# A change to a kernel

A Trainium2 kernel in raw Bass. Each change is traced through the code before it is run; then its result is given, and at the end why.

## The inputs

From the reference program:

~~~python
D_MODEL = 2048
BATCH = 1
SEQ = 256
DEPTH = 1
POOL_WINDOWS = (2, 4, 8, 16)
POOL_GROUP = D_MODEL // 8
POOL_WIDTH = POOL_GROUP * len(POOL_WINDOWS)
ATTN_HEADS = 16
ATTN_KV_HEADS = 4
ATTN_HEAD_DIM = 64
ATTN_WINDOW = 128
ATTN_BLOCK = 128
Q_WIDTH = ATTN_HEADS * ATTN_HEAD_DIM
KV_WIDTH = ATTN_KV_HEADS * ATTN_HEAD_DIM
RET_HEADS = 4
RET_KEY_DIM = 256
RET_VALUE_DIM = 512
RET_CHUNK = 128
RQK_WIDTH = RET_HEADS * RET_KEY_DIM
RV_WIDTH = RET_HEADS * RET_VALUE_DIM
FFN_HIDDEN = 5632
RMS_EPS = 1e-6
N_BRANCHES = 3
IN_SPLITS = (POOL_WIDTH, Q_WIDTH, KV_WIDTH, KV_WIDTH, RQK_WIDTH, RQK_WIDTH, RV_WIDTH, RV_WIDTH)
IN_WIDTH = int(sum(IN_SPLITS))
IN_OFFSETS = tuple(int(o) for o in np.cumsum(IN_SPLITS)[:-1])
kernel_name = "hybrid_gated_pool_swa_retention_macaron"
_drawn_inputs = setup_inputs
def setup_inputs(seed: int = 0) -> dict:
    key = jax.random.key(seed)
    ks = jax.random.split(key, 32)
    f32 = jnp.float32
    def dense(k, shape, fan_in):
        return jax.random.normal(k, shape, f32) * (fan_in ** -0.5)
    def gain(k, shape):
        return 1.0 + 0.05 * jax.random.normal(k, shape, f32)
    L, D, F = DEPTH, D_MODEL, FFN_HIDDEN
    return {
        "x": jax.random.normal(ks[0], (BATCH, SEQ, D), f32),
        "ffn1_pre": gain(ks[1], (L, D)),
        "ffn1_up": dense(ks[2], (L, D, 2 * F), D),
        "ffn1_down": dense(ks[3], (L, F, D), F),
        "ffn1_post": gain(ks[4], (L, D)),
        "mix_pre": gain(ks[5], (L, D)),
        "w_in": dense(ks[6], (L, D, IN_WIDTH), D),
        "pool_w": dense(ks[7], (L, len(POOL_WINDOWS), POOL_GROUP, POOL_GROUP), POOL_GROUP),
        "pool_scale": gain(ks[8], (L, POOL_WIDTH)),
        "attn_sinks": jax.random.normal(ks[9], (L, ATTN_HEADS), f32),
        "ret_norm": gain(ks[10], (L, RV_WIDTH)),
        "w_pool_out": dense(ks[11], (L, POOL_WIDTH, D), POOL_WIDTH),
        "w_attn_out": dense(ks[12], (L, Q_WIDTH, D), Q_WIDTH),
        "w_ret_out": dense(ks[13], (L, RV_WIDTH, D), RV_WIDTH),
        "w_gate": dense(ks[14], (L, D, N_BRANCHES * D), D),
        "w_out": dense(ks[15], (L, D, D), D),
        "mix_post": gain(ks[16], (L, D)),
        "ffn2_pre": gain(ks[17], (L, D)),
        "ffn2_up": dense(ks[18], (L, D, 2 * F), D),
        "ffn2_down": dense(ks[19], (L, F, D), F),
        "ffn2_post": gain(ks[20], (L, D)),
    }
def setup_inputs(seed=0):
    import zlib
    import numpy as np
    out = dict(_drawn_inputs(seed))
    spreads = {}
    factors = {'ret_norm': 3.008, 'ffn2_post': 3.634, 'pool_scale': 3.216, 'attn_sinks': 2.86}
    for name, (base, spread) in spreads.items():
        noise = np.random.default_rng([zlib.crc32(name.encode()), seed]).standard_normal(out[name].shape)
        drawn = base * np.exp(spread * noise) if base else spread * noise
        out[name] = __import__('jax').numpy.asarray(drawn.astype(out[name].dtype))
    for name, factor in factors.items():
        out[name] = (out[name] * factor).astype(out[name].dtype)
    return out
~~~

## The kernel

This version passes the check below. Parts that the changes do not touch are left out, as marked.

~~~python
import concourse.bass as bass
from concourse import mybir
from contextlib import ExitStack
P = 128
D = 2048
SEQ = 256
MT = SEQ // P
FFN = 5632
STRIP = 512
CH = D // STRIP
SLOTS = 4
KG = 2
# ... lines 13 to 26 left out
NUP = FFN // STRIP
SECTIONS = [("up0", NUP, 2 * GD, 2), ("down0", CH // 2, 2 * GF, 2),
            ("kv", 1, GD, 1), ("heads", KVH, 4 * GD, 4), ("merge", CH, 4 * GD + 2 * GH, 6), ("out", CH // 2, 2 * GD, 2),
            ("up1", NUP, 2 * GD, 2), ("down1", CH // 2, 2 * GF, 2)]
# ... lines 31 to 74 left out
def hybrid_trunk(nc, t, out):
# ... lines 76 to 88 left out
    with ctx:
        place = {"at": 16512}
        def sb(name, shape, dt, at=None):
            size = 4
            for n in shape[1:]:
                size *= n
            if at is None:
                at = place["at"]
                place["at"] += -(-size // 32) * 32
            return nc.alloc_sbuf_tensor_at(name, shape, dt, offset=at)
# ... lines 99 to 102 left out
        w_raw = sb("w_raw", [P, SLOTS, KG * STRIP], f32)
        w_hi = sb("w_hi", [P, SLOTS, KG * STRIP], f32r)
        w_lo = sb("w_lo", [P, SLOTS, KG * STRIP], f32r)
        tmp_at = place["at"]
        gate_sb = sb("gate_sb", [P, MT, STRIP], f32)
        hid_sb = sb("hid_sb", [P, MT, STRIP], f32)
        junk = sb("junk", [P, D], f32, at=tmp_at)
        ident = sb("ident", [P, P], f32)
        dist = sb("dist", [P, 2 * P], f32)
        pre_gain = sb("pre_gain", [P, 3, KD], f32)
        ret_gain = sb("ret_gain", [P, KD], f32)
        pool_gain = sb("pool_gain", [P, KD // 2], f32)
        neg_slope = sb("neg_slope", [P, HEADS], f32)
        sink = sb("sink", [P, HEADS], f32)
        neg_sink = sb("neg_sink", [P, HEADS], f32)
        sq_pre = sb("sq_pre", [P, MT], f32)
        sq_strip = sb("sq_strip", [P, 2, MT], f32)
        sq_post = sb("sq_post", [P, 3, MT], f32)
        sq_o = sb("sq_o", [P, MT], f32)
        mean_sq = sb("mean_sq", [P, 7, MT], f32)
        rs_pre = sb("rs_pre", [P, 3, MT], f32)
# ... lines 124 to 129 stand in the diff
        den = sb("den", [P, QPK], f32)
        rden = sb("rden", [P, QPK], f32)
        r = place["at"]
        act_hi = sb("act_hi", [P, KF, SEQ], f32r, at=r)
        act_lo = sb("act_lo", [P, KF, SEQ], f32r, at=r + 4 * KF * SEQ)
        post_gain = sb("post_gain", [P, D], f32, at=r + 8 * KF * SEQ)
        assert r + 8 * KF * SEQ + 4 * D <= nc.sbuf_usable_end
        y_ffn = sb("y_ffn", [P, KD, SEQ], f32, at=x_at)
        place["at"] = r
        retT_hi = sb("retT_hi", [P, KD, SEQ], f32r)
        retT_lo = sb("retT_lo", [P, KD, SEQ], f32r)
        attT_hi = sb("attT_hi", [P, KD // 2, SEQ], f32r)
        attT_lo = sb("attT_lo", [P, KD // 2, SEQ], f32r)
# ... lines 143 to 152 left out
        o_junk = sb("o_junk", [P, STRIP], f32, at=s_at)
# ... lines 154 to 162 left out
        merged = sb("merged", [P, CH, MT, STRIP], f32, at=m_at)
        y_mix = sb("y_mix", [P, KD, SEQ], f32, at=m_at)
        assert m_at + 4 * CH * MT * STRIP <= r + 8 * KF * SEQ
        ys = [y_ffn, y_mix, y_ffn]
        acc = [[ctx.enter_context(nc.psum_tensor(f"acc{q}{m}", [P, STRIP], f32)) for m in range(MT)] for q in range(2)]
        bank = [ctx.enter_context(nc.psum_tensor(f"bank{b}", [P, STRIP], f32)) for b in range(4)]
# ... lines 169 to 185 left out
        out_landed = sem("out_landed")
        setup_done = sem("setup_done")
# ... lines 188 to 191 left out
        y_ready = sem("y_ready")
        y_scaled = sem("y_scaled")
        h_ready = sem("h_ready")
# ... lines 195 to 225 left out
        def wait_strip(eng, sec, i, n):
            eng.wait_ge(w_used, group(sec, i, n) + 1 + SLOTS)
        def wait_strip_read(eng, sec, i, k):
            eng.wait_ge(acc_read[pair_of(sec, k)], strip_in_pair(sec, i, k) + 2)
        def wait_filled(eng, piece, b, n=0):
            eng.wait_ge(filled[b], use(piece, b, n) + 1)
        def wait_read(eng, piece, b, n=0):
            eng.wait_ge(read[b], use(piece, b, n) + 2)
        def wait_rounded(eng, piece, b, n=0):
            eng.wait_ge(rounded[b], use(piece, b, n, SPLITS) + 1)
        def chunk_bank(name, c, m):
            j = MT * c + m if name == "x0" else CH * m + c
            return j % 4, j // 4
        def tile(x, k, m):
            return x[:, k:k + 4, m * P:(m + 1) * P]
        def y_of(y, c, m):
# ... lines 242 to 248 stand in the diff
                eng.wait_ge(h_ready, MT * sum(DVE_CHUNKS[:blk]) + m * on_dve + c + 1)
            else:
                eng.wait_ge(h_ready_pool, MT * sum(CH - d for d in DVE_CHUNKS[:blk]) + m * (CH - on_dve) + c - on_dve + 1)
        MEAN = {"pre0": 0, "post0": 1, "pre1": 3, "o": 4, "post1": 4 + KVH, "pre2": 6 + KVH, "post2": 7 + KVH}
        MEAN_ROW = {"pre0": 0, "post0": 1, "pre1": 2, "o": 3, "post1": 4, "pre2": 5, "post2": 6}
        AHEAD = {"down0": 0, "merge": CH // 2, "out": CH // 2 + CH, "down1": CH + CH}
        SQUARES, at = {}, 0
        for name, sets in (("pre0", 1), ("down0", CH), ("pre1", 1), ("out", CH), ("pre2", 1), ("down1", CH)):
# ... lines 257 to 266 stand in the diff
                s = n % SLOTS
                sp.wait_ge(w_split, group(sec, i, n) + 1)
                sp.dma_start(slot(s), src).then_inc(w_landed[s], 16)
            def slot(s):
                return w_raw[:, s, :].rearrange("p (kk n) -> p kk n", kk=KG)
            def load_two_blocks(sec, i, n, src0, src1):
                s, half = n % SLOTS, STRIP // 2
                sp.wait_ge(w_split, group(sec, i, n) + 1)
                sp.dma_start(slot(s)[:, :, 0:half], src0).then_inc(w_landed[s], 16)
                sp.dma_start(slot(s)[:, :, half:], src1).then_inc(block1_landed[s], 16)
            def up_loads(f):
                with sp.Fori(0, NUP) as i:
                    for n in range(2 * GD):
                        col = i * STRIP + (n // GD) * FFN
                        load(f"up{f}", i, n, up[f][n % GD][:, :, ds(col, STRIP)])
                        if f == 0 and n in (1, 3):
                            with sp.If(i < 1):
                                for c in ((1,) if n == 1 else (2, 3)):
                                    load_x(c)
            def down_loads(f):
                with sp.Fori(0, CH // 2) as i:
                    for n in range(2 * GF):
                        load(f"down{f}", i, n, down[f][n % GF][:, :, ds((2 * i + n // GF) * STRIP, STRIP)])
# ... lines 290 to 295 stand in the diff
            for n in range(GD):
                load("kv", 0, n, w_in[n][:, :, OFF_K:OFF_K + STRIP])
            with sp.Fori(0, KVH) as g:
                for n in range(4 * GD):
                    strip, k = n // GD, n % GD
                    if strip < 2:
                        off = OFF_XP if strip == 0 else OFF_RQ
                        load_two_blocks("heads", g, n, w_in[k][:, :, ds(g * PG + off, PG)],
                                        w_in[k][:, :, ds(g * PG + (off + KVH * PG), PG)])
                    else:
                        off = OFF_RV if strip == 2 else OFF_RG
                        load("heads", g, n, w_in[k][:, :, ds(g * RVD + off, STRIP)])
            with sp.Fori(0, CH) as c:
                n = 0
                for br in range(3):
                    for k in range(GD):
                        load("merge", c, n, w_gate[k][:, :, ds(c * STRIP + br * D, STRIP)])
                        n += 1
                    for k in range(GD if br == 2 else GH):
                        load("merge", c, n, w_branch[br][k][:, :, ds(c * STRIP, STRIP)])
                        n += 1
            with sp.Fori(0, CH // 2) as i:
                for n in range(2 * GD):
                    load("out", i, n, w_out[n % GD][:, :, ds((2 * i + n // GD) * STRIP, STRIP)])
# ... lines 320 to 327 stand in the diff
            def per_k_tile(v):
                return v.rearrange("(k p) -> p k", p=P)
            def on_all(v, n):
                return v.rearrange("(a n) -> a n", a=1).broadcast_to([P, n])
            ctx.enter_context(nc.allow_non_contiguous_dma(reason="a few KB of gains, one element for each partition"))
            pool.dma_start(pre_gain[:, 0, :], per_k_tile(t["ffn1_pre"][0])).then_inc(gain0_landed, 16)
            pool.memset(minus_half[:, :], -0.5).then_inc(setup_done, 1)
            pool.wait_ge(x_landed[CH - 1], 16)
            for f, name in ((1, "mix_pre"), (2, "ffn2_pre")):
                pool.dma_start(pre_gain[:, f, :], per_k_tile(t[name][0])).then_inc(consts_landed, 16)
            pool.dma_start(ret_gain[:, :], per_k_tile(t["ret_norm"][0])).then_inc(consts_landed, 16)
            pool.dma_start(pool_gain[:, :], per_k_tile(t["pool_scale"][0])).then_inc(consts_landed, 16)
            pool.dma_start(dist[:, :], t["c_dist"]).then_inc(consts_landed, 16)
            pool.dma_start(neg_slope[:, :], t["c_neg_slope"]).then_inc(consts_landed, 16)
            pool.dma_start(sink[:, :], on_all(t["attn_sinks"][0], HEADS)).then_inc(consts_landed, 16)
            pool.dma_start(post_gain[:, :], on_all(t["ffn1_post"][0], D)).then_inc(gain_landed, 16)
            pool.wait_ge(setup_done, 1)
            def rsqrt(what, dst, g=0):
                pool.wait_ge(mean_ready, MEAN[what] + g + 1)
                pool.tensor_tensor(dst, mean_sq[:, MEAN_ROW[what], :], minus_half[:, :], ALU.pow).then_inc(rs_ready, 1)
            scaled = {"n": 0}
            def residual(blk):
                for m in range(MT):
                    row = MEAN_ROW[f"post{blk}"]
                    pool.wait_ge(mean_ready, MEAN[f"post{blk}"] + m + 1)
                    pool.tensor_tensor(rs_post[:, blk, m:m + 1], mean_sq[:, row, m:m + 1], minus_half[:, m:m + 1],
# ... lines 354 to 360 stand in the diff
                        hc, y = four(h[:, m, c * STRIP:(c + 1) * STRIP]), tile(ys[blk], 4 * c, m)
                        scaled["n"] += 1
                        pool.tensor_scalar(y, y, rs_post[:, blk, m:m + 1], None, ALU.mult).then_inc(y_scaled, 1)
                        pool.wait_ge(y_scaled, scaled["n"])
                        pool.tensor_tensor(hc, hc, y, ALU.add).then_inc(h_ready_pool, 1)
            rsqrt("pre0", rs_pre[:, 0, :])
            residual(0)
            wait_strip(pool, "down0", CH // 2 - 1, 2 * GF - 1)
            pool.memset(k_pad[:, :, :, :], 0.0).then_inc(pads_zeroed, 1)
            pool.memset(v_now[:, :, :], 0.0).then_inc(pads_zeroed, 1)
            def tables(g):
                pool.dma_start(decay[:, :], t["c_decay"][g]).then_inc(tables_landed, 16)
                pool.dma_start(band[:, :], t["c_band"][g]).then_inc(tables_landed, 16)
                pool.dma_start(pool_w[:, :, :], t["pool_w"][0][g].rearrange("(k p) n -> p k n", p=P)).then_inc(tables_landed, 16)
            tables(0)
            rsqrt("pre1", rs_pre[:, 1, :])
# ... lines 377 to 388 left out
        def _(pe):
            def products(sec, i, n, hi, lo, kt, k, first, last, tiles=range(MT)):
# ... lines 391 to 396 left out
                for kk in range(KG):
                    for m in tiles:
                        xh = hi[:, kt + kk, m * P:(m + 1) * P]
                        xl = lo[:, kt + kk, m * P:(m + 1) * P]
                        wh = w_hi[:, s, kk * STRIP:(kk + 1) * STRIP]
                        wl = w_lo[:, s, kk * STRIP:(kk + 1) * STRIP]
# ... lines 403 to 407 left out
                elif last:
                    mm.then_inc(tile0_done, 1)
            def tile_by_tile(groups, between={}):
                product, ns = groups
                for m in range(MT):
                    for j, n in enumerate(ns):
                        product(n, (m,))
                        if (m, j) in between:
                            between[m, j]()
# ... lines 417 to 426 left out
            def transpose_h(blk, c, m):
                if blk == 0:
                    pe.wait_ge(x_landed[c], 16)
                else:
                    wait_h(pe, blk - 1, m, c)
                transpose_chunk(f"x{blk}", c, m, h[:, m, c * STRIP:(c + 1) * STRIP])
# ... lines 433 to 446 left out
                    claim(f"hidden{f}", m, p)
                    for k in range(4):
                        last = transpose(bank[m][:, k * P:(k + 1) * P], hid_sb[:, m, k * P:(k + 1) * P])
                    last.then_inc(filled[m], 1)
            def head(product, i, transpose_piece):
                def pieces(*cs):
                    def do():
                        if i is None:
                            for c in cs:
                                transpose_piece(c, 1)
                        else:
                            with pe.If(i < 1):
# ... lines 459 to 465 stand in the diff
                        with pe.If(i > final - 1):
                            for c in (0, 1):
                                transpose_piece(c, 0)
                tile_by_tile((product, range(total - SLOTS, total)), {(1, SLOTS - 2): pieces})
            def swiglu(f):
                with pe.Fori(0, NUP) as i:
                    def product(n, tiles=range(MT)):
                        k = n % GD
                        if n < GD:
                            wait_xT(f"x{2 * f}", k, tiles)
                        products(f"up{f}", i, n, xT_hi, xT_lo, KG * k, n // GD, k == 0, k == GD - 1, tiles)
                    if f == 1:
                        head(product, i, lambda c, m: transpose_h(2, c, m))
                    for n in range(SLOTS if f == 1 else 0, 2 * GD):
# ... lines 480 to 488 stand in the diff
                with pe.Fori(0, CH // 2) as i:
                    def product(n, tiles=range(MT)):
                        k = n % GF
                        if k == GF - 2 and tiles[0] == 0:
                            for m in range(MT):
                                wait_read(pe, f"hidden{f}", m, NUP - 1)
                        products(f"down{f}", i, n, act_hi, act_lo, KG * k, n // GF, k == 0, k == GF - 1, tiles)
                    for n in range(2 * GF - SLOTS):
                        product(n)
                        if n == SLOTS:
                            with pe.If(i < 1):
                                hidden_transposes(f, NUP - 1)
                    tail(product, 2 * GF, i, CH // 2 - 1, (lambda c, m: transpose_h(1, c, m)) if f == 0 else None)
            pe.sem_inc(w_used, SLOTS)
            for b in range(4):
                pe.sem_inc(read[b], 1)
# ... lines 505 to 512 stand in the diff
            def kv_product(n, tiles=range(MT)):
                wait_xT("x1", n, tiles)
                products("kv", 0, n, xT_hi, xT_lo, KG * n, 0, n == 0, n == GD - 1, tiles)
            head(kv_product, None, lambda c, m: transpose_h(1, c, m))
            for n in range(SLOTS, GD):
                kv_product(n)
            def k_transposes():
                wait_strip_read(pe, "kv", 0, 0)
                for b in range(4):
                    m, odd = b % 2, b // 2
                    claim("k", b)
                    for g in range(KVH):
# ... lines 525 to 545 left out
            def scores(g, m):
                piece, w = f"score{m}", P * (m + 1)
                per_bank = STRIP // w
# ... lines 549 to 649 left out
            with pe.Fori(0, CH) as c:
                n = 0
                for br in range(3):
# ... lines 653 to 667 left out
                    def product(n, tiles=range(MT)):
                        k = n - start
                        products("merge", c, n, *branch[br], KG * k, 2 * br + 1, k == 0, k == ng - 1, tiles)
                    for k in range(ng - SLOTS if br == 2 else ng):
                        product(start + k)
                    if br == 2:
                        tail(product, 4 * GD + 2 * GH, c, CH - 1, transpose_merged)
# ... lines 675 to 677 left out
            with pe.Fori(0, CH // 2) as i:
                def product(n, tiles=range(MT)):
# ... lines 680 to 683 left out
                head(product, i, transpose_merged)
                for n in range(SLOTS, 2 * GD - SLOTS):
                    product(n)
                tail(product, 2 * GD, i, CH // 2 - 1, lambda c, m: transpose_h(2, c, m))
# ... lines 688 to 691 left out
        def _(act):
            def round_group(sec, i, n):
                ahead = n + SLOTS
                def round_it(block1=None):
                    s = n % SLOTS
                    act.wait_ge(w_landed[s], group_landed(sec, i, ahead))
                    if block1 is not None:
                        act.wait_ge(block1_landed[s], block1)
                    act.wait_ge(w_used, group(sec, i, ahead) + 1)
                    act.activation(w_hi[:, s, :], w_raw[:, s, :], ACT.Copy).then_inc(w_rounded, 1)
                if sec == "kv" and ahead >= GD:
                    round_it(block_landed(0, ahead - GD))
                elif sec == "heads" and ahead >= 4 * GD:
# ... lines 705 to 708 left out
                elif sec == "heads" and two_blocks(ahead):
# ... lines 710 to 712 left out
            def transposed_hi(name, c, m, gain):
                b, n = chunk_bank(name, c, m)
                wait_filled(act, name, b, n)
                if gain is None:
                    last = act.activation(tile(xT_hi, 4 * c, m), four(bank[b][:, :]), ACT.Copy)
                else:
                    for k in range(4):
                        last = act.activation(xT_hi[:, 4 * c + k, m * P:(m + 1) * P], bank[b][:, k * P:(k + 1) * P],
                                              ACT.Copy, scale=gain[:, 4 * c + k:4 * c + k + 1])
                last.then_inc(rounded[b], 1)
            def tail(sec, i, total, final, tile0, strip_done, name, gain):
                tile0()
                round_group(sec, i, total - 4)
                round_group(sec, i, total - 3)
                with act.If(i > final - 1):
                    transposed_hi(name, 0, 0, gain)
                round_group(sec, i, total - 2)
                strip_done()
                with act.If(i < final):
                    round_group(sec, i, total - 1)
            def boundary(sec, total, final, name, gain):
                transposed_hi(name, 1, 0, gain)
                round_group(sec, final, total - 1)
                for c in (2, 3):
                    transposed_hi(name, c, 0, gain)
                for c in range(CH):
                    transposed_hi(name, c, 1, gain)
# ... lines 740 to 743 left out
            def hidden_hi(f, p):
                for m in range(MT):
                    wait_filled(act, f"hidden{f}", m, p)
                    act.activation(act_hi[:, ds(4 * p, 4), m * P:(m + 1) * P],
                                   bank[m][:, :].rearrange("p (k n) -> p k n", n=P), ACT.Copy).then_inc(rounded[m], 1)
            def output_square(sec, i, k, m):
                act.wait_ge(squares, SQUARES[sec] + i * 2 * MT + k * MT + m + 1)
                act.activation(junk[:, 0:STRIP], acc[pair_of(sec, k)][m][:, :], ACT.Square,
                               accum_out=sq_strip[:, k, m:m + 1]).then_inc(squares, 1)
            def output_strips(sec, i, ng, name, gain, hook=None):
                for n in range(2 * ng - SLOTS):
# ... lines 755 to 759 left out
                    if hook is not None and n == SLOTS:
# ... lines 761 to 767 left out
                if name is not None:
                    tail(sec, i, 2 * ng, CH // 2 - 1, tile0, strip_done, name, gain)
# ... lines 770 to 777 left out
            def swiglu(f):
# ... lines 779 to 794 left out
                            pair = pair_of(sec, 0)
                            for m in range(MT):
                                last = act.activation(gate_sb[:, m, :], acc[pair][m][:, :], ACT.Silu,
                                                      scale=rs_pre[:, 2 * f, m:m + 1])
                            last.then_inc(acc_read[pair], 1)
                with act.Fori(0, CH // 2) as i:
                    def hook():
                        with act.If(i < 1):
                            hidden_hi(f, NUP - 1)
                    if f == 0:
                        output_strips("down0", i, GF, "x1", pre_gain[:, 1, :], hook)
                    else:
                        output_strips("down1", i, GF, None, None, hook)
# ... lines 808 to 813 stand in the diff
                    transposed_hi("x0", c, m, pre_gain[:, 0, :])
                if c < 2:
                    for n in (2 * c, 2 * c + 1):
                        round_group("up0", 0, n - SLOTS)
            for c in range(CH):
                act.wait_ge(x_landed[c], 16)
            act.wait_ge(consts_landed, 16 * NCONST)
            swiglu(0)
            boundary("down0", 2 * GF, CH // 2 - 1, "x1", pre_gain[:, 1, :])
# ... lines 823 to 829 stand in the diff
                for b in (0, 1):
                    wait_filled(act, "k", b)
                    act.activation(kT[:, 0, :, b * P:(b + 1) * P], bank[b][:, :].rearrange("p (g n) -> p g n", n=P),
                                   ACT.Copy).then_inc(read[b], 1)
            def ret_hi(g):
                for half in range(2):
                    wait_filled(act, "ret", half, g)
                    for kk in range(2):
                        k = g * 4 + (2 * half + kk)
                        last = act.activation(retT_hi[:, ds(k, 1), :].rearrange("p a n -> p (a n)"),
                                              bank[half][:, kk * SEQ:(kk + 1) * SEQ], ACT.Copy, scale=ret_gain[:, ds(k, 1)])
                    last.then_inc(rounded[half], 1)
            def strip_out(g, n, k, func):
# ... lines 843 to 855 left out
            def att_hi(g, m):
                wait_filled(act, f"pv{m}", 1, g)
                act.activation(attT_hi[:, ds(2 * g, 2), m * P:(m + 1) * P],
                               bank[1][:, 0:2 * P].rearrange("p (k n) -> p k n", n=P), ACT.Copy).then_inc(rounded[1], 1)
            with act.Fori(0, KVH) as g:
                for n in range(4 * GD):
# ... lines 862 to 867 left out
                    if n == 7:
                        strip_out(g, n, 0, ACT.Copy)
                    if n == 8:
                        wait_filled(act, "q", 0, g)
                        act.activation(qT[:, :, :].rearrange("p k n -> p (k n)"), bank[0][:, :], ACT.Copy,
                                       scale=DH ** -0.5).then_inc(read[0], 1)
                    if n == 10:
                        wait_filled(act, "pool", 1, g)
                        for kk in range(2):
                            last = act.activation(poolT_hi[:, ds(2 * g + kk, 1), :].rearrange("p a n -> p (a n)"),
                                                  bank[1][:, kk * SEQ:(kk + 1) * SEQ], ACT.Copy,
# ... lines 879 to 882 left out
                    if n == 14:
                        wait_filled(act, "probT1", 2, g)
                        act.activation(pT[:, 0:2, :].rearrange("p h n -> p (h n)"), bank[2][:, :], ACT.Copy).then_inc(read[2], 1)
                    if n == 16:
                        att_hi(g, 1)
                    if n == 17:
                        wait_filled(act, "rq", 0, g)
                        act.activation(rqT[:, :, :].rearrange("p k n -> p (k n)"), bank[0][:, :], ACT.Copy).then_inc(read[0], 1)
                    if n == 18:
                        exps(g, 0)
                    if n == 21:
                        wait_filled(act, "probT0", 2, g)
                        act.activation(pT[:, :, 0:P], bank[2][:, :].rearrange("p (h n) -> p h n", n=P), ACT.Copy).then_inc(read[2], 1)
                    if n == 23:
                        strip_out(g, n, 2, ACT.Copy)
# ... lines 898 to 913 left out
                            ret_hi(KVH - 1)
                    if n in (7, 19, 31):
                        k = (7, 19, 31).index(n)
                        wait_strip(act, "merge", c, n)
                        if k:
                            wait_strip_read(act, "merge", c, 2 * k - 1)
                        pair = pair_of("merge", 2 * k)
                        for m in range(MT):
                            last = act.activation(gate_sb[:, m, :], acc[pair][m][:, :], ACT.Sigmoid,
                                                  scale=rs_pre[:, 1, m:m + 1])
                        last.then_inc(acc_read[pair], 1)
                tail("merge", c, NM, CH - 1, lambda: None, lambda: None, "merged", None)
            boundary("merge", NM, CH - 1, "merged", None)
# ... lines 927 to 938 stand in the diff
            def link(ins, i=0, per=0):
                step["n"] += 1
                ins.then_inc(dve_step, 1)
                dve.wait_ge(dve_step, step["base"] + i * per + step["n"])
            def rest_group(sec, i, n):
                s = n % SLOTS
                dve.wait_ge(w_rounded, group(sec, i, n + SLOTS) + 1)
                dve.tensor_tensor(w_lo[:, s, :], w_raw[:, s, :], w_hi[:, s, :].bitcast(f32), ALU.subtract).then_inc(w_split, 1)
            def transposed_lo(name, c, m, gain):
                b, n = chunk_bank(name, c, m)
                wait_rounded(dve, name, b, n)
                if gain is None:
                    last = dve.tensor_tensor(tile(xT_lo, 4 * c, m), four(bank[b][:, :]),
                                             tile(xT_hi, 4 * c, m).bitcast(f32), ALU.subtract)
                else:
                    for k in range(4):
                        cols = slice(m * P, (m + 1) * P)
                        last = dve.scalar_tensor_tensor(xT_lo[:, 4 * c + k, cols], bank[b][:, k * P:(k + 1) * P],
                                                        gain[:, 4 * c + k:4 * c + k + 1], xT_hi[:, 4 * c + k, cols].bitcast(f32),
                                                        ALU.mult, ALU.subtract)
                last.then_inc(read[b], 1)
# ... lines 960 to 967 left out
                dve.wait_ge(sq_added, MT * (blk * CH + 2 * i + k) + m + 1)
                dve.tensor_tensor(sq_post[:, blk, m:m + 1], sq_post[:, blk, m:m + 1], sq_strip[:, k, m:m + 1],
                                  ALU.add).then_inc(sq_added, 1)
            def output_y(blk, sec, i, k, m):
                c = 2 * i + k
                return dve.tensor_tensor(y_of(ys[blk], c, m), four(acc[pair_of(sec, k)][m][:, :]),
                                         four(post_gain[:, ds(c * STRIP, STRIP)]), ALU.mult)
            def output_mean(blk, m):
                scale = 1.0 if blk == 1 else 4.0
                dve.wait_ge(sq_added, MT * (CH * (blk + 1) - 1) + m + 2)
                dve.tensor_scalar(mean_sq[:, MEAN_ROW[f"post{blk}"], m:m + 1], sq_post[:, blk, m:m + 1], scale / D,
                                  scale * EPS, ALU.mult, ALU.add).then_inc(mean_ready, 1)
            def updates(blk, m):
                dve.wait_ge(rs_ready, MEAN[f"post{blk}"] + m + 1)
                for c in range(DVE_CHUNKS[blk]):
                    hc = four(h[:, m, c * STRIP:(c + 1) * STRIP])
                    dve.scalar_tensor_tensor(hc, tile(ys[blk], 4 * c, m), rs_post[:, blk, m:m + 1], hc,
                                             ALU.mult, ALU.add).then_inc(h_ready, 1)
            def output_strips(blk, sec, i, ng, name, gain, hook=None):
                final = CH // 2 - 1
                for n in range(2 * ng - SLOTS):
                    if n == ng - 1:
                        wait_strip(dve, sec, i, n)
                        for m in range(MT):
                            add_squares(blk, sec, i, 0, m)
                            last = output_y(blk, sec, i, 0, m)
                        last.then_inc(acc_read[pair_of(sec, 0)], 1)
                    rest_group(sec, i, n)
                    if hook is not None and n == SLOTS:
                        hook()
                dve.wait_ge(tile0_done, AHEAD[sec] + i + 1)
                add_squares(blk, sec, i, 1, 0)
                with dve.If(i > final - 1):
                    output_mean(blk, 0)
                output_y(blk, sec, i, 1, 0).then_inc(y_ready, 1)
                with dve.If(i > final - 1):
                    updates(blk, 0)
                if name is not None:
                    rest_group(sec, i, 2 * ng - 4)
                    rest_group(sec, i, 2 * ng - 3)
                    with dve.If(i > final - 1):
                        transposed_lo(name, 0, 0, gain)
                    rest_group(sec, i, 2 * ng - 2)
                else:
                    with dve.If(i < final):
                        for n in range(2 * ng - SLOTS, 2 * ng - 1):
                            rest_group(sec, i, n)
                wait_strip(dve, sec, i, 2 * ng - 1)
# ... lines 1016 to 1029 stand in the diff
                    transposed_lo(name, c, 1, gain)
            def input_mean(blk):
                dve.wait_ge(squares, SQUARES[f"pre{blk}"] + MT + 1)
                dve.tensor_scalar(mean_sq[:, MEAN_ROW[f"pre{blk}"], :], sq_pre[:, :], 1.0 / D, EPS, ALU.mult, ALU.add).then_inc(mean_ready, 1)
            def swiglu(f):
                sec = f"up{f}"
                with dve.Fori(0, NUP) as i:
                    for n in range(2 * GD):
                        rest_group(sec, i, n)
                        if n == SLOTS:
                            with dve.If(i < 1):
                                input_mean(2 * f)
                            with dve.If(i > 0):
# ... lines 1043 to 1050 left out
                with dve.Fori(0, CH // 2) as i:
# ... lines 1052 to 1054 left out
                    if f == 0:
                        output_strips(0, "down0", i, GF, "x1", pre_gain[:, 1, :], hook)
                    else:
                        output_strips(2, "down1", i, GF, None, None, hook)
# ... lines 1059 to 1061 left out
            for c in range(CH):
                for m in range(MT):
                    transposed_lo("x0", c, m, pre_gain[:, 0, :])
                if c < 2:
                    for n in (2 * c, 2 * c + 1):
                        rest_group("up0", 0, n - SLOTS)
            dve.wait_ge(consts_landed, 16 * NCONST)
            swiglu(0)
            boundary("down0", 2 * GF, CH // 2 - 1, "x1", pre_gain[:, 1, :], 0)
            for n in range(GD):
                rest_group("kv", 0, n)
# ... lines 1073 to 1078 left out
            for m in range(MT):
# ... lines 1080 to 1082 left out
                last = dve.tensor_scalar(v_sb[:, m, :], kv[:, KVH * DH:STRIP], rs_pre[:, 1, m:m + 1], None, ALU.mult)
# ... lines 1084 to 1100 left out
            def biased_scores(g, m):
                w = P * (m + 1)
                per_bank = STRIP // w
# ... lines 1104 to 1118 left out
            def probabilities(g, m):
                w = P * (m + 1)
                dve.wait_ge(exp_done, 2 * g + (1 if m == 1 else 2))
                link(dve.tensor_tensor(den[:, :], den[:, :], sink_exp[:, :], ALU.add), g, LINKS)
                link(dve.reciprocal(rden[:, :], den[:, :]), g, LINKS)
                for hd in range(QPK):
                    last = dve.tensor_scalar(s_sb[:, hd, 0:w], s_sb[:, hd, 0:w], rden[:, hd:hd + 1], None, ALU.mult)
                last.then_inc(prob_ready, 1)
            def att_lo(g, m):
                wait_rounded(dve, f"pv{m}", 1, g)
                hi = attT_hi[:, ds(2 * g, 2), m * P:(m + 1) * P].bitcast(f32)
                dve.tensor_tensor(attT_lo[:, ds(2 * g, 2), m * P:(m + 1) * P],
                                  bank[1][:, 0:2 * P].rearrange("p (k n) -> p k n", n=P), hi, ALU.subtract).then_inc(read[1], 1)
            step["base"], step["n"] = step["base"] + step["n"], 0
            with dve.Fori(0, KVH) as g:
                dve.wait_ge(sink_negated, 1)
# ... lines 1135 to 1140 stand in the diff
                            k_odd()
                        with dve.If(g > 0):
                            ret_lo(before(g, KVH))
                    if n == 8:
                        wait_filled(dve, "window", 2, g)
                        dve.tensor_copy(winT[:, :, :].rearrange("p k n -> p (k n)"), bank[2][:, :]).then_inc(read[2], 1)
                    if n == 10:
                        biased_scores(g, 1)
                        maxima(g, 1)
                        wait_rounded(dve, "pool", 1, g)
                        for kk in range(2):
                            last = dve.scalar_tensor_tensor(poolT_lo[:, ds(2 * g + kk, 1), :].rearrange("p a n -> p (a n)"),
                                                            bank[1][:, kk * SEQ:(kk + 1) * SEQ], pool_gain[:, ds(2 * g + kk, 1)],
# ... lines 1154 to 1161 stand in the diff
                    if n == 15:
                        wait_strip(dve, "heads", g, n)
                        pair = pair_of("heads", 1)
                        wait_filled(dve, "window", 2, g)
                        for m in range(MT):
                            last = dve.tensor_scalar(gate_sb[:, m, :], acc[pair][m][:, :], rs_pre[:, 1, m:m + 1], None, ALU.mult)
                        last.then_inc(acc_read[pair], 1)
                    if n == 16:
                        biased_scores(g, 0)
                        att_lo(g, 1)
                        maxima(g, 0)
                    if n == 17:
                        wait_filled(dve, "rk", 3, g)
# ... lines 1175 to 1179 left out
                    if n == 19:
                        probabilities(g, 0)
# ... lines 1182 to 1206 left out
            with dve.Fori(0, CH) as c:
                for n in range(NM - SLOTS):
                    rest_group("merge", c, n)
# ... lines 1210 to 1222 left out
                rest_group("merge", c, NM - 4)
                rest_group("merge", c, NM - 3)
                with dve.If(c > CH - 2):
                    transposed_lo("merged", 0, 0, None)
                rest_group("merge", c, NM - 2)
                wait_strip(dve, "merge", c, NM - 1)
                gated(c, 2, 1).then_inc(acc_read[pair_of("merge", 5)], 1)
                with dve.If(c < CH - 1):
                    rest_group("merge", c, NM - 1)
# ... lines 1232 to 1274 left out
~~~

## The check

Each version is built for the chip and then run in the instruction-level simulator with its race detector on. The run must end, and the outputs must be finite and agree with the reference within bounds. A version can fail by a data race, a semaphore race, a deadlock, NaN or inf, wrong values, a read of memory that it has not written, or a refusal by the build. The simulator fills memory that was never written with NaN and refuses most reads of bytes that still belong to an earlier tile. The race detector takes semaphore waits and drains, with what follows from them, as order. Queue order serves between TensorE's matmuls and transposes, except in the row-tile case below; on another engine it does not order a compute instruction's write after an earlier compute instruction's read, whatever the distance. It also counts as data races, when nothing orders them, two engines on one PSUM bank and 32-partition quadrant, reads included; two matmuls from different row tiles of one tiling mode into one bank and quadrant; and two Pool instructions in which different Q7 cores both read or both write the same 16 partitions, the cores being counted from each operand's start partition. A wait on an engine's compute instruction covers its earlier compute instructions. Most reads of SBUF or PSUM bytes last written under another tensor's name are refused, padding included.

## Change 1, to the kernel above

~~~diff
--- before.py
+++ after.py
@@ -124,6 +124,7 @@
         rs_post = sb("rs_post", [P, 3, MT], f32)
         rs_o = sb("rs_o", [P, MT], f32)
         minus_half = sb("minus_half", [P, MT], f32)
+        warm = sb("warm", [P, 1], f32)
         neg_max = sb("neg_max", [P, QPK], f32)
         sink_arg = sb("sink_arg", [P, QPK], f32)
         sink_exp = sb("sink_exp", [P, QPK], f32)
@@ -242,7 +243,7 @@
             return y[:, ds(4 * c, 4), m * P:(m + 1) * P]
         def four(ap):
             return ap.rearrange("p (k n) -> p k n", n=P)
-        DVE_CHUNKS = (2, 2, 3)
+        DVE_CHUNKS = (3, 3, CH)
         def wait_h(eng, blk, m, c):
             on_dve = DVE_CHUNKS[blk]
             if c < on_dve:
@@ -257,10 +258,6 @@
             SQUARES[name], at = at, at + sets * MT
         NCONST = 7
         block = ctx.enter_context(nc.Block())
-        def store(eng, m, c):
-            wait_h(eng, 2, m, c)
-            eng.dma_start(out[0][m * P:(m + 1) * P, c * STRIP:(c + 1) * STRIP],
-                          h[:, m, c * STRIP:(c + 1) * STRIP]).then_inc(out_landed, 16)
         @block.sync
         def _(sp):
             def load(sec, i, n, src):
@@ -290,6 +287,10 @@
             def load_x(c):
                 cols = slice(c * STRIP, (c + 1) * STRIP)
                 sp.dma_start(h[:, :, cols], t["x"][0].rearrange("(m p) n -> p m n", p=P)[:, :, cols]).then_inc(x_landed[c], 16)
+            def store(m, c):
+                wait_h(sp, 2, m, c)
+                sp.dma_start(out[0][m * P:(m + 1) * P, c * STRIP:(c + 1) * STRIP],
+                             h[:, m, c * STRIP:(c + 1) * STRIP]).then_inc(out_landed, 16)
             load_x(0)
             up_loads(0)
             down_loads(0)
@@ -320,8 +321,8 @@
             up_loads(1)
             down_loads(1)
             for m in range(MT):
-                for c in range(DVE_CHUNKS[2]):
-                    store(sp, m, c)
+                for c in range(CH):
+                    store(m, c)
             sp.wait_ge(out_landed, 16 * MT * CH)
         @block.gpsimd
         def _(pool):
@@ -354,7 +355,7 @@
                                        ALU.pow).then_inc(rs_ready, 1)
                     pool.wait_ge(rs_ready, MEAN[f"post{blk}"] + m + 1)
                     for c in range(DVE_CHUNKS[blk], CH):
-                        if c == CH - 1 and m == 0:
+                        if m == 0 and c == CH - 1:
                             pool.wait_ge(y_ready, (blk + 1) * CH // 2)
                         elif c == CH - 1:
                             wait_strip_read(pool, ("down0", "out", "down1")[blk], CH // 2 - 1, 1)
@@ -459,7 +460,7 @@
                                 for c in cs:
                                     transpose_piece(c, 1)
                     return do
-                tile_by_tile((product, range(SLOTS)), {(0, SLOTS - 2): pieces(0, 1), (0, SLOTS - 1): pieces(2, 3)})
+                tile_by_tile((product, range(SLOTS)), {(0, SLOTS - 1): pieces(0, 1), (1, 0): pieces(2, 3)})
             def tail(product, total, i, final, transpose_piece):
                 def pieces():
                     if transpose_piece is not None:
@@ -480,9 +481,8 @@
                         product(n)
                         if f == 0 and n < 2:
                             with pe.If(i < 1):
-                                for c in ((1,) if n == 0 else (2, 3)):
-                                    for m in range(MT):
-                                        transpose_h(0, c, m)
+                                for m in range(MT):
+                                    transpose_h(0, n + 2, m)
                         if n == SLOTS:
                             with pe.If(i > 0):
                                 hidden_transposes(f, before(i, NUP))
@@ -505,8 +505,9 @@
             for q in range(2):
                 pe.sem_inc(acc_read[q], 1)
             pe.wait_ge(ident_landed, 16)
-            for m in range(MT):
-                transpose_h(0, 0, m)
+            for c in (0, 1):
+                for m in range(MT):
+                    transpose_h(0, c, m)
             swiglu(0)
             for c in (2, 3):
                 transpose_h(1, c, 0)
@@ -808,6 +809,8 @@
             act.sem_inc(squares, 1)
             act.sem_inc(o_squares, 1)
             act.dma_start(ident[:, :], t["c_ident"]).then_inc(ident_landed, 16)
+            act.wait_ge(setup_done, 1)
+            act.activation(warm[:, :], minus_half[:, 0:1], ACT.Copy)
             act.wait_ge(gain0_landed, 16)
             for c in range(CH):
                 for m in range(MT):
@@ -823,7 +826,7 @@
             for n in range(GD):
                 round_group("kv", 0, n)
                 if n == 2:
-                    for c in (1, 3):
+                    for c in (DVE_CHUNKS[0] - 1, CH - 1):
                         wait_h(act, 0, 1, c)
                     input_squares(1)
             def k_even():
@@ -927,12 +930,9 @@
             with act.Fori(0, CH // 2) as i:
                 output_strips("out", i, GD, "x2", pre_gain[:, 2, :])
             boundary("out", 2 * GD, CH // 2 - 1, "x2", pre_gain[:, 2, :])
-            for c in (1, 3):
+            for c in (DVE_CHUNKS[1] - 1, CH - 1):
                 wait_h(act, 1, 1, c)
             swiglu(1)
-            for m in range(MT):
-                for c in range(DVE_CHUNKS[2], CH):
-                    store(act, m, c)
         @block.vector
         def _(dve):
             step = {"base": 0, "n": 0}
@@ -1016,14 +1016,17 @@
                 add_squares(blk, sec, i, 1, 1)
                 with dve.If(i > final - 1):
                     output_mean(blk, 1)
+                    if name is not None:
+                        transposed_lo(name, 1, 0, gain)
                 output_y(blk, sec, i, 1, 1).then_inc(acc_read[pair_of(sec, 1)], 1)
                 with dve.If(i < final):
                     rest_group(sec, i, 2 * ng - 1)
             def boundary(sec, total, final, name, gain, blk=None):
-                transposed_lo(name, 1, 0, gain)
+                if blk is None:
+                    transposed_lo(name, 1, 0, gain)
+                rest_group(sec, final, total - 1)
                 if blk is not None:
                     updates(blk, 1)
-                rest_group(sec, final, total - 1)
                 for c in (2, 3):
                     transposed_lo(name, c, 0, gain)
                 for c in range(CH):
@@ -1135,6 +1138,8 @@
                 wait_strip_read(dve, "kv", 0, 0)
                 link(dve.tensor_copy(v_now[:, :, DH:2 * DH], v_sb[:, :, ds(g * DH, DH)]), g, LINKS)
                 for n in range(4 * GD):
+                    if n == 12:
+                        probabilities(g, 1)
                     rest_group("heads", g, n)
                     if n == 3:
                         with dve.If(g < 1):
@@ -1154,8 +1159,6 @@
                                                             poolT_hi[:, ds(2 * g + kk, 1), :].rearrange("p a n -> p (a n)").bitcast(f32),
                                                             ALU.mult, ALU.subtract)
                         last.then_inc(read[1], 1)
-                    if n == 12:
-                        probabilities(g, 1)
                     if n == 14:
                         wait_filled(dve, "probT1", 3, g)
                         dve.tensor_copy(pT[:, 2:4, :].rearrange("p h n -> p (h n)"), bank[3][:, :]).then_inc(read[3], 1)
~~~

### Trace

**Step 1. Hunks in order.**
- `warm` [P,1]: 32 bytes added before `r`.
- `DVE_CHUNKS` (2,2,3) → (3,3,4): splits of `h` updates, counts of `h_ready` and `h_ready_pool`.
- `store` moves into the sync function; `sp` issues all 8 stores.
- Pool `residual`: a condition reordered.
- PE `head`: places of the tile-1 transposes. `swiglu`/start: chunk 1 of x0 transposed earlier.
- ACT: a `warm` copy; `wait_h` chunks; its stores removed.
- DVE: `transposed_lo(name, 1, 0)` moves into `output_strips`; `rest_group` precedes `updates(blk, 1)`.
- DVE: `probabilities(g, 1)` moves before `rest_group` 12.

**Step 2. Space and `warm`.** If the hidden lines 99 to 102 hold `h`, `xT_hi` and `xT_lo` at 16384 bytes each, the sum is 16512 + 49152 + 49152 (weights) + 8192 (gate, hid) = 123008. The printed small tensors, `warm` included, bring `r` to 125536. Adding 90112 + 8192 gives 223840, against 229376 for 224 KiB. The slack of this FFN layout (`act_hi`, `act_lo`, `post_gain`) is 5536 bytes, although the exact usable end is not printed. `minus_half` is written by `pool.memset(...).then_inc(setup_done, 1)` and ACT waits `setup_done` 1. `warm` is never read. Closed.

**Step 3. Counts of `h_ready`.** Block 0 gives 3 chunks × 2 tiles = 6, block 1 another 6, block 2 gives 8. `wait_h(sp, 2, 1, 3)` asks for 12 + 4 + 3 + 1 = 20, which equals the total. The pool count for blocks 0 and 1 is 2 each, and `c - on_dve + 1` with c=3 gives 1 for m=0 and 2 for m=1 in block 0. ACT waits on chunks (2, 3): the last DVE chunk and the only Pool chunk. `out_landed` still sees 8 × 16 = 128. Consistent.

**Step 4. PE start.** Chunks 0 and 1 of x0 use j = 0..3, one bank each, so nothing has to be freed. Does `x_landed[1]` arrive? `sp` issues it after weight groups 0 and 1, which fill empty slots. After `product(0)`, chunk 2 reuses banks 0 and 1, freed by `transposed_lo` of chunk 0; after `product(1)`, chunk 3 reuses banks 2 and 3. Groups 2 and 3 need k tiles 4..7 (chunk 1) and group 4 needs chunk 2. ACT and DVE take the chunks in the same order. No cycle here.

**Step 5. `head`.** Tile 0 with groups 0..3 needs chunks 0 and 1 of m=0. After (0,3) come chunks 0 and 1 of m=1, then `product(0, (1,))` needs chunk 0 of m=1, which was issued. After (1,0) come chunks 2 and 3. Banks are c for both tiles, so m=1 waits for the reads of m=0, which DVE performs first. Closed by that order.

**Step 6. DVE boundary.** In the last strip `transposed_lo(name, 1, 0, gain)` now precedes `output_y(blk, sec, i, 1, 1)`. Can ACT reach `transposed_hi(name, 1, 0)` without that later increment of `acc_read`? ACT passes `strip_done()`, whose squares DVE has already consumed in `add_squares(blk, sec, i, 1, 1)`, and then boundary begins with that transpose. PE transposes h chunk 1, m=0, after `updates(blk, 0)`. No printed dependence on the late `acc_read` appears. `rest_group(final, total - 1)` before `updates(blk, 1)` waits on ACT's rounding, which follows `transposed_hi(name, 1, 0)` and needs the current section's last PE group, not the m=1 updates.

**Step 7. `probabilities(g, 1)`.** It waits `exp_done` 2g + 1. ACT's rounding for n=12 needs the split made by `rest_group` n=8, already done. The ACT line that issues `exps(g, 1)` is left out. The order of `link` calls relative to n=10 is unchanged, so the counts hold.

**Step 8. Who writes `y` before each update?** For blocks 0 and 1, DVE updates chunks 0..2. In the final strip (i=1), chunk 2 is the k=0 strip, written before `output_mean(blk, 0)`. `updates` waits `rs_ready`; Pool raises that only after `mean_ready` from `output_mean`, and a wait on a DVE instruction covers its earlier ones. So chunks 0..2 are ordered for m=0. Chunk 3 belongs to Pool, which waits `y_ready` for m=0 and `wait_strip_read` for m=1.

**Step 9. Block 2.** `range(DVE_CHUNKS[2], CH)` is now empty on Pool, so its `y_ready` wait disappears there. Chunk 3 moves to DVE. The final-strip sequence for m=0 is:
- `output_mean(blk, 0)`, which increments `mean_ready`;
- `output_y(blk, sec, i, 1, 0).then_inc(y_ready, 1)`, which writes `y_ffn[:, 12:16, 0:128]`;
- `updates(blk, 0)`: wait `rs_ready` ≥ MEAN["post2"] + 1, then c = 0, 1, 2, 3, where c=3 reads `tile(ys[2], 12, 0)`.

Does the `rs_ready` wait cover the `output_y`? Its chain starts at `output_mean`, one instruction earlier, so it does not. Does any other wait lie between? `updates` is printed whole: one wait, then four `scalar_tensor_tensor` with increments only. No DVE line waits `y_ready` there.

**Step 10. Is same-engine order enough?** The Trainium skill's VectorE page says that the pipeline drain does not make a same-engine read-after-write safe and that a semaphore is needed; it also says one intervening DVE op removed the staleness in silicon measurements, and three updates intervene here. The detector, though, takes semaphore waits and drains as order and grants queue order to TensorE. The kernel agrees: `add_squares` waits `sq_added` before rereading `sq_post` with many `rest_group` calls between, and `link` waits after dependent DVE steps. The pair is therefore unordered for the check.

**Step 11. m=1.** `output_y(blk, sec, i, 1, 1)` increments `acc_read` after `output_mean(blk, 1)`, so `updates(2, 1)` has the same gap for chunk 3. Its call site is left out; m=0 suffices.

**Step 12. Weighing.** Slots, counts, banks and progress close on the printed lines. The remaining fault is the unordered DVE write and read of `y_ffn` chunk 3, m=0, in the last strip of `down1`, present on every schedule. The values would probably be right in time, so the forecast is a data race report. The doubt is whether the detector tolerates a read after write three DVE instructions apart.

Verdict before the run: it fails with a data race (chance of passing: 24 in 100).

### Result

The version failed with a data race.

~~~text
RaceCondition: Single-core race (core 0)
READ(y_ffn_84) without proper synchronization with prior op WRITE(y_ffn_84) which is DVE instruction #1350, but this READ is only synchronized with DVE instructions through #1349.
Prior Instruction I-9829 : DVE TensorTensor out=[dt.float32@y_ffn_84_set:R[DVE_tmp_9845][[4096, 128], [256, 4], [1, 128]]] in=[dt.float32@acc00_set:[[512, 128], [1, 512]], dt.float32@post_gain_83_set:R[DVE_tmp_9837][[2048, 128], [1, 512]]] op=AluOpType.mult  update:S[y_ready]++1
Current Instruction I-9853 : DVE TensorScalarPtr out=[dt.float32@h_49_set+1536:[[4096, 128], [1, 512]]] in=[dt.float32@y_ffn_84_set+3072:[[4096, 128], [256, 4], [1, 128]], dt.float32@rs_post_72_set+4:[[6, 128], [1, 1]], dt.float32@h_49_set+1536:[[4096, 128], [1, 512]]] op0=AluOpType.mult reverse0=False op1=AluOpType.add reverse1=False apply_transpose=False is_tensor_scalar_addr=False is_scalar_tensor_tensor=True is_tensor_tensor_scan=False negate_second_output=False  update:S[h_ready]++1
~~~

## Trying a fix

Step 9 found it: #1350 is `output_y(blk, sec, i, 1, 0)`; the reader, at `h` +1536 and `rs_post` +4, is block 2, m=0, c=3, ordered only through #1349. `updates` must wait for `y_ready` there, and for `acc_read` in step 11's m=1 case.

~~~diff
--- before.py
+++ after.py
@@ -981,4 +981,8 @@
                 dve.wait_ge(rs_ready, MEAN[f"post{blk}"] + m + 1)
                 for c in range(DVE_CHUNKS[blk]):
+                    if c == CH - 1 and m == 0:
+                        dve.wait_ge(y_ready, (blk + 1) * CH // 2)
+                    elif c == CH - 1:
+                        wait_strip_read(dve, "down1", CH // 2 - 1, 1)
                     hc = four(h[:, m, c * STRIP:(c + 1) * STRIP])
                     dve.scalar_tensor_tensor(hc, tile(ys[blk], 4 * c, m), rs_post[:, blk, m:m + 1], hc,
~~~

Only block 2 reaches chunk 3 on DVE. For m=0 the wait asks for 6, the total of two increments in each of three blocks. For m=1 it asks for the last `down1` strip, as Pool did before the change. Both increments precede their waits in DVE order, so neither should deadlock, and no space changes. The remaining risk is a second fault in the moved stores or in left-out lines. Chance of passing: 90 in 100.

The patched version passed the check.

The run confirms the cause and both added waits together; it was not run on a chip. The patch cures the fault with true order. DVE must see its own `output_y` of the same tile finish before it updates chunk 3, and every part of the change stays. That both increments precede their waits holds on printed lines for m=0; for m=1 the forecast guessed at the left-out call of `updates`. The `acc_read` wait was not tested alone.

## Why change 1 failed

The rule that decides the case comes from the check: DVE queue order does not order this read after the write, while a semaphore wait or a drain would. A wait on an engine's compute instruction covers that instruction, the earlier compute instructions of that engine and what those had waited for, but nothing issued later. Before the change chunk 3 belonged to Pool, which waited `y_ready` for m=0 and `wait_strip_read` for m=1 before it touched `y`.

On a chip, the VectorE page of the Trainium skill says queue order and the drain do not make such a read safe, but that one intervening DVE op removed the staleness in its measured cases. Here the updates of chunks 0 to 2 intervene, so likely only the checker objects; not run.

The trace in hindsight. The forecast before the first run was right. Step 9 decided it, by seeing that the `rs_ready` chain starts one instruction before `output_y`. The recount gives 123008, 125536, 223840 and a slack of 5536 for the FFN layout in step 2, 20 `h_ready` increments in step 3, and three intervening updates in step 10. Step 2 rested on a guess about left-out lines, step 6 partly on the left-out `strip_done`, step 7 on the unprinted `exps(g, 1)`, and step 11 on an unprinted call site. The result settles step 12's doubt: three DVE instructions between do not satisfy the detector. The m=1 gap of step 11 was never reported, because the first run stopped at m=0; the patched version adds a wait for it too.

To carry over. When work moves from one engine to another, list the waits the old engine did before each access. If the new engine is also the writer, check that some wait or drain covers the write itself and not just an instruction issued before it.
